# A change to a kernel

A Trainium2 kernel in Tile. Each change is traced through the code before it is run; then its result is given, and at the end why.

## The inputs

From the reference program:

~~~python
D_MODEL = 1024
BATCH = 1
SEQ = 512
DEPTH = 1
GRID_W = 64
CTX_LEN = 256
N_HEADS = 8
N_KV_HEADS = 2
HEAD_DIM = 128
ATTN_DIM = N_HEADS * HEAD_DIM
KV_DIM = N_KV_HEADS * HEAD_DIM
Q_BLOCK = 128
ROPE_THETA = 10000.0
ROPE_AXIS_DIM = HEAD_DIM // 2
SSM_DIM = 512
SSM_GROUP = 16
N_SSM_GROUPS = SSM_DIM // SSM_GROUP
SSM_STATE = 64
N_DIRECTIONS = 2
DT_MIN = 1e-3
DT_MAX = 1e-1
N_BRANCHES = 2
Q_END = ATTN_DIM
K_END = Q_END + KV_DIM
V_END = K_END + KV_DIM
U_END = V_END + SSM_DIM
D_IN = U_END + N_BRANCHES * D_MODEL
D_FF = 2816
CONV_W = 3
N_MOD = 6
EPS = 1e-6
kernel_name = 'hybrid_s5_gqa_convffn_dit_prefix'
~~~

The reference program's inputs, by name, type and shape:

~~~text
x: float32 [1, 512, 1024]
c: float32 [1, 1024]
ctx: float32 [1, 256, 1024]
c_ctx: float32 [1024]
w_mod: float32 [1, 1024, 6144]
b_mod: float32 [1, 6144]
norm1_w: float32 [1, 1024]
norm2_w: float32 [1, 1024]
w_in: float32 [1, 1024, 4096]
q_norm_w: float32 [1, 128]
k_norm_w: float32 [1, 128]
w_attn_br: float32 [1, 1024, 1024]
ssm_lambda_re: float32 [1, 2, 32, 64]
ssm_lambda_im: float32 [1, 2, 32, 64]
ssm_log_dt: float32 [1, 2, 32]
ssm_b_re: float32 [1, 2, 32, 64, 16]
ssm_b_im: float32 [1, 2, 32, 64, 16]
ssm_c_re: float32 [1, 2, 32, 16, 64]
ssm_c_im: float32 [1, 2, 32, 16, 64]
ssm_d: float32 [1, 512]
w_glu: float32 [1, 512, 2048]
w_out: float32 [1, 1024, 1024]
w_up: float32 [1, 1024, 5632]
conv_w: float32 [1, 3, 5632]
conv_b: float32 [1, 5632]
w_down: float32 [1, 2816, 1024]
final_norm_w: float32 [1024]
~~~

## The kernel

This version passes the check below.

~~~python
import math
from contextlib import ExitStack
import concourse.bass as bass
import concourse.tile as tile
from concourse import mybir
from concourse._compat import with_exitstack
from concourse.tile_scheduler import get_on_chip_tiles_written_by_instruction
F32 = mybir.dt.float32
F32R = mybir.dt.float32r
I32 = mybir.dt.int32
AF = mybir.ActivationFunctionType
OP = mybir.AluOpType
AX = mybir.AxisListType
D = 1024
KT = 8
L = 512
LC = 256
HEADS = 8
KVH = 2
HD = 128
REP = HEADS // KVH
NKEY = LC + L
NJ = 22
EPS = 1e-6
WR = 3
LOADS = "xxcww"
WU_V = ()
PO2 = 2
PO3 = 0
PAB2 = 2
WAB_V = ()
WO_V = (1, 3, 5, 7)
MODS_ATT = [[0], [1], [2], [3], [4], [5], [6], [7]]
NP = 8
NPT = 3
QN = 1
NGA = 8
FILL = [[("glu", 2 * i), ("glu", 2 * i + 1)] for i in range(4)] + [[]] * 4
MAGIC = 12582912.0
TWO_PI = 2.0 * math.pi
TWO_PI_LO = 6.283185005187988
PI_LO = 3.1415925025939941
C1 = 6.28125
C2 = 0.0019350051879882812
C3 = TWO_PI - C1 - C2
PV_BMOD, PV_N1, PV_N2, PV_FN = 0, 48, 56, 64
PV_QK, PV_C, PV_CW, PV_CB = 72, 74, 90, 222
PV_N = 266
CS_ID, CS_KA, CS_KB = 0, 128, 128 + 48
CS_E = 128 + 48 + 128
CS_D = CS_E + 2
CS_N = CS_D + 16
TC = 8
NC = (L + LC) // TC
NL = L // TC
@with_exitstack
def hybrid_layer_kernel(ctx: ExitStack, tc: tile.TileContext, io, out):
    nc = tc.nc
    V, A, G, T, S = nc.vector, nc.scalar, nc.gpsimd, nc.tensor, nc.sync
    sb = ctx.enter_context(tc.tile_pool(name="sb", bufs=1))
    phase = ExitStack()
    scr = phase.enter_context(tc.tile_pool(name="ssm", bufs=1))
    def tz(shape, tag, bufs=1, dt=F32):
        return tl(shape, tag, bufs, dt, scr)
    pp = ctx.enter_context(tc.tile_pool(name="pp", bufs=1, space=bass.MemoryType.PSUM))
    def tl(shape, tag, bufs=1, dt=F32, pool=None):
        return (pool or sb).tile([128] + list(shape), dt, tag=tag, name=tag, bufs=bufs)
    def t2(n=512):
        return tl([n], "tg", 4)
    SLOTS = {"x8": 2, "h8": 4, "c8": 2, "y8": 1, "w8": 2, "g12": 2, "k12": 1}
    def k8(tag, shape, dt=F32):
        return tl(shape, tag, SLOTS[tag], dt)
    def rows(tag, dt=F32R, alloc=k8):
        t = [alloc(tag, [4, 512], dt) for _ in range(2)]
        return [t[i // 4][:, i % 4] for i in range(8)]
    def bank(name="ps", tag="a"):
        return pp.tile([128, 512], F32, tag=tag, name=name, bufs=2)
    acts = {"load": None, "run": []}
    def nosync(ins, prev):
        tc.add_manual_dep(ins, prev.name, mybir.DependencyInfo(mybir.DependencyClass.NoSync, mybir.DependencyReason.DATA),
                          reason="order")
    def table(name):
        i = A.preload_act_table_set(name).ins
        for p in acts["run"]:
            nosync(i, p)
        acts["load"], acts["run"] = i, [i]
    def act(*a, **k):
        i = A.activation(*a, **k).ins
        nosync(i, acts["load"])
        acts["run"].append(i)
    def bank2(name="ps2"):
        return pp.tile([128, 2, 512], F32, tag="s", name=name, bufs=2)
    def f(x):
        return x.bitcast(F32)
    last = [None]
    def mm(ps, l, r, start, stop):
        last[0] = T.matmul(ps, l, r, start=start, stop=stop).ins
    def mm3(ps, l, r, start, stop):
        mm(ps, l[0], r[0], start, False)
        mm(ps, l[1], r[0], False, False)
        mm(ps, l[0], r[1], False, stop)
    def split(src, hi, lo, eng=V):
        A.copy(hi, src)
        eng.tensor_tensor(lo, src, f(hi), op=OP.subtract)
    def weight(src, shape, eng=G, to=None):
        h, l = to or (tl(shape, "wh", 2, F32R), tl(shape, "wl", 2, F32R))
        n, c = (shape[0], shape[1]) if len(shape) > 1 else (1, shape[0])
        step = max(1, 512 // c)
        for i in range(0, n, step):
            m = min(step, n - i)
            pieces = (src, h, l) if len(shape) == 1 else (src[:, i:i + m], h[:, i:i + m], l[:, i:i + m])
            r = tl([m, c] if len(shape) > 1 else [c], "wr", WR)
            S.dma_start(r, pieces[0])
            split(r, pieces[1], pieces[2], eng)
        return h, l
    def ap_of(base, dims, part=None):
        return bass.AP(tensor=base.tensor, offset=base.offset, ap=[base.ap[0]] + dims)
    def in_order():
        seen, last = set(), {}
        for i in list(nc.cur_bb.bb.instructions):
            for t in get_on_chip_tiles_written_by_instruction(i):
                if t.name in seen:
                    continue
                seen.add(t.name)
                p = last.get(t.tag)
                if p is not None and p.name != i.name:
                    nosync(i, p)
                last[t.tag] = i
    pv = tl([PV_N], "pv")
    S.dma_start(pv, io["pv"])
    sp = tz([96], "sp")
    S.dma_start(sp, io["sp"])
    sd = tl([4], "sd")
    cst = tl([CS_N], "cst")
    S.dma_start(cst, io["cst"])
    ident = cst[:, CS_ID:CS_ID + 128]
    ones = tl([128], "ones")
    G.memset(ones, 1.0)
    cc = tl([8], "cc")
    for i, val in enumerate([EPS, 0.5 * math.pi, MAGIC, 1.0, 0.0, 0.0, 1.0]):
        G.memset(cc[:, i:i + 1], val)
    eps, half_pi, magic, pick = cc[:, 0:1], cc[:, 1:2], cc[:, 2:3], cc[:, 3:7]
    wms = {}
    def load_wm():
        k = len(wms)
        if k < KT:
            wms[k] = k8("w8" if k & 2 else "g12", [KT, 256])
            S.dma_start(wms[k], io["wmA"][k])
    x = [None] * 8
    cx = k8("y8", [KT, LC])
    i = 0
    for what in LOADS:
        if what == "x":
            xt = k8("x8", [4, L])
            S.dma_start(xt, io["x"][:, 4 * i:4 * i + 4])
            x[4 * i:4 * i + 4] = [xt[:, j] for j in range(4)]
            i += 1
        elif what == "c":
            S.dma_start(cx, io["ctx"])
            S.dma_start(sd, io["sd"])
        else:
            load_wm()
    table("natural_log_exp_and_others")
    cs = tl([16], "cs")
    cin = pv[:, PV_C:PV_C + 16]
    act(cs, cin, AF.Exp, scale=-1.0)
    V.tensor_scalar(cs, cs, 1.0, None, op0=OP.add)
    V.reciprocal(cs, cs)
    V.tensor_tensor(cs, cs, cin, op=OP.mult)
    cz = tl([KT, 32], "cz")
    G.memset(cz, 0.0)
    V.tensor_copy(cz[:, :, 0:2], cs.rearrange("p (k m) -> p k m", m=2))
    sel = cst[:, CS_E:CS_E + 2]
    zt = tz([20, 32], "zt")
    zn = []
    def sm(name):
        zn.append(name)
        return zt[:, len(zn) - 1]
    def tt(o, a, b, op, eng=V):
        eng.tensor_tensor(o, a, b, op=op)
    lr, li, ld = sp[:, 0:32], sp[:, 32:64], sp[:, 64:96]
    dtt, ldt, mag, rho, ang = sm("dt"), sm("ldt"), sm("mag"), ld, sm("ang")
    act(dtt, ld, AF.Exp)
    tt(ldt, lr, dtt, OP.mult)
    act(mag, ldt, AF.Exp)
    act(rho, ldt, AF.Exp, scale=float(TC))
    tt(ang, li, dtt, OP.mult)
    def wrap(a, r, n):
        V.tensor_scalar(n, a, 1.0 / TWO_PI, MAGIC, op0=OP.mult, op1=OP.add)
        V.tensor_scalar(n, n, MAGIC, None, op0=OP.subtract)
        V.scalar_tensor_tensor(r, n, -C1, a, op0=OP.mult, op1=OP.add)
        V.scalar_tensor_tensor(r, n, -C2, r, op0=OP.mult, op1=OP.add)
        V.scalar_tensor_tensor(r, n, -C3, r, op0=OP.mult, op1=OP.add)
    z1, z2, ang8 = sm("n"), sm("n2"), sm("a8")
    r1, r8 = sm("r1"), sm("r8")
    wrap(ang, r1, z1)
    V.tensor_scalar(r1, r1, PI_LO, -PI_LO, op0=OP.min, op1=OP.max)
    table("silu_and_others")
    sn, co, ab = sm("sn"), sm("co"), sm("ab")
    act(sn, r1, AF.Sin)
    A.activation(ab, r1, AF.Abs)
    act(co, ab, AF.Sin, scale=-1.0, bias=half_pi)
    V.tensor_scalar(ang8, ang, float(TC), None, op0=OP.mult)
    wrap(ang8, r8, z2)
    fr, fhi, flo = sm("fr"), sm("fhi"), sm("flo")
    V.tensor_scalar(fr, r8, 1.0 / TWO_PI, None, op0=OP.mult)
    V.tensor_scalar(fhi, fr, 192.0, None, op0=OP.add)
    V.tensor_scalar(fhi, fhi, 192.0, None, op0=OP.subtract)
    tt(flo, fr, fhi, OP.subtract)
    pw = tz([8, 2, 32], "tab", 2)
    pf = tz([8, 2, 32], "tab", 2)
    tt(pw[:, 0, 0], mag, co, OP.mult)
    tt(pw[:, 0, 1], mag, sn, OP.mult)
    def cmul(o, a, b, n):
        c1, c2 = tz([8, 32], "bb", 2)[:, 0:n], tz([8, 32], "bb", 2)[:, 0:n]
        br, bi = (b[:, None, i].to_broadcast([128, n, 32]) for i in range(2))
        tt(c1, a[:, :, 0], br, OP.mult)
        tt(c2, a[:, :, 1], bi, OP.mult)
        tt(o[:, :, 0], c1, c2, OP.subtract)
        tt(c1, a[:, :, 0], bi, OP.mult)
        tt(c2, a[:, :, 1], br, OP.mult)
        tt(o[:, :, 1], c1, c2, OP.add)
    cmul(pw[:, 1:2], pw[:, 0:1], pw[:, 0], 1)
    cmul(pw[:, 2:4], pw[:, 0:2], pw[:, 1], 2)
    cmul(pw[:, 4:8], pw[:, 0:4], pw[:, 3], 4)
    den, nr, c1, c2 = sm("den"), sm("nr"), sm("c1"), sm("c2")
    tt(c1, lr, lr, OP.mult)
    tt(c2, li, li, OP.mult)
    tt(den, c1, c2, OP.add)
    V.reciprocal(den, den)
    V.tensor_scalar(nr, pw[:, 0, 0], 1.0, None, op0=OP.subtract)
    ni = pw[:, 0, 1]
    tt(c1, nr, lr, OP.mult)
    tt(c2, ni, li, OP.mult)
    tt(c1, c1, c2, OP.add)
    tt(pf[:, 0, 0], c1, den, OP.mult)
    tt(c1, ni, lr, OP.mult)
    tt(c2, nr, li, OP.mult)
    tt(c1, c1, c2, OP.subtract)
    tt(pf[:, 0, 1], c1, den, OP.mult)
    cmul(pf[:, 1:8], pw[:, 0:7], pf[:, 0], 7)
    ws, hs = tz([2, 32, 8], "ws"), tz([2, 32, 8], "hs")
    for o, i, up in ((ws, pf, 0), (hs, pw, 0)):
        iv = i.rearrange("p e r (c d) -> p d r c e", d=2)
        ov = o.rearrange("p r (c d) e -> p d r c e", d=2)
        A.copy(ov[:, 0], iv[:, 0])
        A.copy(ov[:, 1], iv[:, 1, :, :, ::-1])
    ka = cst[:, CS_KA:CS_KA + 48].rearrange("p (c a) -> p c a", c=8)
    kb = cst[:, CS_KB:CS_KB + 128].rearrange("p (c a) -> p c a", c=8)
    wa, wb = tz([32, 6], "wa"), tz([32, 16], "wb")
    for kk, w, n in ((ka, wa, 6), (kb, wb, 16)):
        def by_s(t):
            return t.rearrange("p (s c) a -> p s (c a)", s=4)
        kx = kk.rearrange("p c a -> p (c a)")[:, None].to_broadcast([128, 4, 8 * n])
        fh = fhi[:, :, None].to_broadcast([128, 32, n])
        fl = flo[:, :, None].to_broadcast([128, 32, n])
        ta, tq = tz([32, n], "p", 3), tz([32, n], "p", 3)
        A.copy(by_s(ta), kx)
        tt(tq, ta, fl, OP.mult)
        tt(ta, ta, fh, OP.mult)
        tt(w, ta, tq, OP.add)
        V.tensor_scalar(tq, ta, MAGIC, None, op0=OP.add)
        V.tensor_scalar(tq, tq, MAGIC, None, op0=OP.subtract)
        tt(w, w, tq, OP.subtract)
    table("natural_log_exp_and_others")
    def sum_squares(acc, src, i, last, ps):
        if i == 0:
            A.activation(acc, src, AF.Square)
            return
        sq = t2(acc.shape[1])
        A.activation(sq, src, AF.Square)
        if i < last:
            V.tensor_tensor(acc, acc, sq, op=OP.add)
        else:
            mm(ps, ones, acc, True, False)
            mm(ps, ones, sq, False, True)
    def rstd_of(ps, n, dst, scale, b):
        act(dst, ps, AF.Ln, scale=scale, bias=b)
        act(dst, dst, AF.Exp, scale=-0.5)
    def rstd_first(src, n):
        ps = bank("n1", "b")[:, :n]
        acc = tz([n], "p", 3)
        for k in range(KT):
            sum_squares(acc, src(k), k, KT - 1, ps)
        rs = tz([n], "rs" if n == L else "rsc")
        rstd_of(ps, n, rs, 1.0 / D, eps)
        return rs
    rs_x = rstd_first(lambda k: x[k], L)
    rs_c = rstd_first(lambda k: cx[:, k], LC)
    sc1b = tl([8], "sc1b")
    V.tensor_scalar(sc1b, pv[:, PV_BMOD + 8:PV_BMOD + 16], 1.0, None, op0=OP.add)
    am = tl([KT, 2], "am")
    shm = tl([KT, 2], "shm")
    hh, hl = rows("h8"), rows("h8")
    ch, cl = k8("c8", [KT, LC], F32R), k8("c8", [KT, LC], F32R)
    def vec_mat(ps, n, terms):
        for j, (l, r) in enumerate(terms):
            c = 32 * (j % 4)
            last[0] = T.matmul(ps[c:c + 32, 0:n], l, r, start=j < 4, stop=j >= len(terms) - 4, tile_position=(0, c)).ins
    def mod_sums(k):
        ps = bank("mod")
        vec_mat(ps, 256, [(cz[:, j], wms[k][:, j]) for j in range(KT)])
        row = tz([256], "bb", 2)
        V.tensor_copy(row, ps[:, 0:256])
        return ps, row
    def mod_turn(k, ps, row):
        for v in range(2):
            mm(ps[:, 256 + 2 * v:258 + 2 * v], row[:, 128 * v:128 * v + 128], sel, True, True)
        finish(k, ps[:, 256:258], ps[:, 258:260])
    def finish(k, sh, sc):
        V.scalar_tensor_tensor(am[:, k], sc, sc1b[:, k:k + 1],
                               pv[:, PV_N1 + k:PV_N1 + k + 1].to_broadcast([128, 2]), op0=OP.add, op1=OP.mult)
        V.tensor_scalar(shm[:, k], sh, pv[:, PV_BMOD + k:PV_BMOD + k + 1], None, op0=OP.add)
    ul = [bank2("ul") for _ in range(2)]
    uc = [bank("uc", "b") for _ in range(2)]
    sums = mod_sums(0)
    for k in range(KT):
        n = k
        wh, wl = weight(io["wu"][k], [512], V if n in WU_V else G)
        load_wm()
        load_wm()
        turning, sums = sums, mod_sums(k + 1) if k + 1 < KT else None
        mod_turn(k, *turning)
        for src, rs, hi, lo, m in ((x[k], rs_x, hh[k], hl[k], 0), (cx[:, k], rs_c, ch[:, k], cl[:, k], 1)):
            V.scalar_tensor_tensor(src, src, am[:, k, m:m + 1], rs, op0=OP.mult, op1=OP.mult)
            A.activation(hi, src, AF.Identity, bias=shm[:, k, m:m + 1])
            V.scalar_tensor_tensor(lo, src, shm[:, k, m:m + 1], f(hi), op0=OP.add, op1=OP.subtract)
        for s in range(4):
            sl = slice(128 * s, 128 * s + 128)
            w = (wh[:, sl], wl[:, sl])
            mm3(ul[s // 2][:, s % 2], w, (hh[k], hl[k]), n == 0, n == KT - 1)
            mm3(uc[s // 2][:, 256 * (s % 2):256 * (s % 2) + 256], w, (ch[:, k], cl[:, k]),
                n == 0 and s % 2 == 0, n == KT - 1 and s % 2 == 1)
    us_ = []
    dram = ctx.enter_context(tc.tile_pool(name="dram", bufs=1, space=bass.MemoryType.DRAM))
    for s in range(4):
        us = k8("g12", [TC, NC + NL])
        lat = ul[s // 2][:, s % 2].rearrange("p (c t) -> p t c", t=TC)[:, ::-1]
        A.copy(us[:, :, NL:NC], uc[s // 2][:, 256 * (s % 2):256 * (s % 2) + 256].rearrange("p (t c) -> p t c", t=TC))
        A.copy(us[:, :, 0:NL], lat)
        V.tensor_copy(us[:, :, NC:NC + NL], lat)
        ud = dram.tile([128, TC, NC + NL], F32, tag="ud", name="ud", bufs=4)
        S.dma_start(ud, us)
        us_.append(ud)
    def s5_u(s):
        u = tz([8, NC + NL], "u", 2)
        for t in range(TC):
            S.dma_start(u[16 * t:16 * t + 16], us_[s][:, t].rearrange("(j q) c -> q j c", j=8))
        return u
    y = k8("y8", [4, 512])
    wpad = tz([2, 8, 2, 16], "wpad")
    G.memset(wpad, 0.0)
    blocks, tabs = {}, {}
    def built(o, src, scal, s):
        def by(a):
            return scal[:, a, 8 * s:8 * s + 8, :, None].to_broadcast([128, 8, 8, 16])
        b = [src[:, a, :, None, :].to_broadcast([128, 8, 8, 16]) for a in range(2)]
        ov = [o[:, a].rearrange("p k (r q) -> p k r q", r=8) for a in range(2)]
        for a in range(2):
            t = tz([8, 8, 16], "t", 2)
            tt(ov[a], b[0], by(a), OP.mult)
            tt(t, b[1], by(1 - a), OP.mult)
            tt(ov[a], ov[a], t, OP.add if a else OP.subtract)
    def s5_build(s):
        bb, cb_ = tz([2, 8, 16], "bb", 2), tz([2, 8, 16], "bb", 2)
        S.dma_start(bb, io["sb"][s])
        S.dma_start(cb_, io["sc"][s])
        W, H = k8("k12", [2, 8, 128]), k8("w8", [2, 8, 128])
        built(W, bb, ws, s)
        for g in range(2):
            pa = slice(64 * g, 64 * g + 64)
            for ri in range(2):
                src = ap_of(W[pa, ri, 0, 0:], [[256, 4], [128 + 112, 2], [1, 16]])
                dst = ap_of(wpad[pa, ri, 0, g, 0:], [[64, 4], [32, 2], [1, 16]])
                A.activation(dst, src, AF.Copy, scale=-1.0 if ri else 1.0)
        built(H, cb_, hs, s)
        blocks[s] = W, H, cb_
    def s5_lags(s):
        W, H, cb_ = blocks[s]
        kps = bank("kps", "b")
        for o, n, terms in ((0, 112, [(H[:, ri], 16, ri, 1) for ri in range(2)]),
                            (112, 16, [(cb_[:, ri], 0, ri, d) for d in range(2) for ri in range(2)]),
                            (128, 112, [(H[:, ri], 0, ri, 0) for ri in range(2)])):
            for i, (m, c, ri, d) in enumerate(terms):
                for k in range(4):
                    T.matmul(kps[32 * k:32 * k + 32, o:o + n], wpad[:, ri, 2 * k + d].rearrange("p g q -> p (g q)"),
                             m[:, 2 * k + d, c:c + n], start=i == 0, stop=i == len(terms) - 1, tile_position=(0, 32 * k))
        lg = tz([240], "lg")
        A.copy(lg, kps[:, 0:240])
        V.scalar_tensor_tensor(lg[:, 112:128], cst[:, CS_D:CS_D + 16], sd[:, s:s + 1], lg[:, 112:128], op0=OP.mult, op1=OP.add)
        ldr = dram.tile([128, 240], F32, tag="ldr", name="ldr", bufs=4)
        S.dma_start(ldr, lg)
        tp = tz([8, 128], "tp")
        for r in range(TC):
            S.dma_start(tp[16 * r:16 * r + 16], ldr[:, 16 * r:16 * r + 128].rearrange("(j q) l -> q j l", j=8))
        blocks[s] = W, H, tp, s5_u(s)
    def turn(n):
        c = slice(4 * n, 4 * n + 4)
        wv, wq = tz([4, 6, 16], "t", 2), tz([4 * NC], "t", 2)
        tt(wv, wa[:, c, :, None].to_broadcast([128, 4, 6, 16]), wb[:, c, None, :].to_broadcast([128, 4, 6, 16]), OP.add)
        wv = wv.rearrange("p c a b -> p (c a b)")
        A.activation(wq, wv, AF.Identity, bias=magic)
        V.scalar_tensor_tensor(wv, wq, MAGIC, wv, op0=OP.subtract, op1=OP.subtract)
        A.activation(wq, wv, AF.Abs)
        tab = tz([2, 4 * NC], "tab", 2)
        act(tab[:, 0], wq, AF.Sin, scale=-TWO_PI_LO, bias=half_pi)
        act(tab[:, 1], wv, AF.Sin, scale=-TWO_PI_LO)
        tabs[n] = tab
    def s5_drive(s, h):
        W, H, tp, u = blocks[s]
        gp = bank2("gp")
        for k2 in range(2):
            k = 2 * h + k2
            gps = bank("gps", "b")
            for d in range(2):
                for ri in range(2):
                    i = 2 * d + ri
                    T.transpose(gps[:, 128 * i:128 * i + 128], W[:, ri, 2 * k + d], ident)
            gt = tz([4, 128], "gt", 2)
            A.copy(gt, gps.rearrange("p (i n) -> p i n", i=4))
            for d in range(2):
                c = slice(0, NC) if d else slice(NL, NL + NC)
                o = NC * (2 * k2 + d)
                for ri in range(2):
                    for g in range(2):
                        T.matmul(gp[64 * g:64 * g + 64, ri, o:o + NC], gt[:, 2 * d + ri, 64 * g:64 * g + 64],
                                 u[:, 2 * k + g, c], start=True, stop=True, tile_position=(0, 64 * g))
        return gp[:, :, 0:4 * NC]
    def s5_half(s, h, gv, y2):
        W, H, tp, u = blocks[s]
        tab = tabs.pop(2 * s + h)
        p1, p2, z = (tz([2, 4 * NC], "p", 3) for _ in range(3))
        tt(p1, gv, tab[:, None, 0].to_broadcast([128, 2, 4 * NC]), OP.mult)
        tt(p2, gv, tab[:, None, 1].to_broadcast([128, 2, 4 * NC]), OP.mult)
        tt(p1[:, 0], p1[:, 0], p2[:, 1], OP.add)
        tt(p1[:, 1], p2[:, 0], p1[:, 1], OP.subtract)
        for i in range(4):
            c = 8 * s + 4 * h + i
            o = slice(NC * i, NC * i + NC)
            for ri in range(2):
                zi, pi = z[:, ri, o], p1[:, ri, o]
                if i % 2:
                    zi, pi = zi[:, ::-1], pi[:, ::-1]
                V.tensor_tensor_scan(zi, rho[:, c:c + 1].to_broadcast([128, NC]), pi, 0.0, op0=OP.mult, op1=OP.add)
        q1, q2 = (t2().rearrange("p (r k c) -> p r k c", r=2, k=4) for _ in range(2))
        zv = z.rearrange("p r (k d c) -> p d r k c", d=2, c=NC)
        tv = tab.rearrange("p r (k d c) -> p d r k c", d=2, c=NC)
        for j, q in enumerate((q1, q2)):
            qv = q.rearrange("p r (k d) c -> p d r k c", d=2)
            for d in range(2):
                c = slice(1, 1 + NL) if d else slice(NC - NL - 1, NC - 1)
                tt(qv[:, d], zv[:, d, :, :, c], tv[:, d, j, None, :, c].to_broadcast([128, 2, 2, NL]), OP.mult)
        tt(q1[:, 0], q1[:, 0], q2[:, 1], OP.add)
        tt(q1[:, 1], q1[:, 1], q2[:, 0], OP.subtract)
        for k2 in range(2):
            k = 2 * h + k2
            o = slice(NL * k, NL * k + NL)
            for g in range(2):
                mm(y2[:, g, o], tp[:, 2 * k + g], u[:, 2 * k + g, NC:NC + NL], True, False)
            for d in range(2):
                for ri in range(2):
                    for g in range(2):
                        pa = slice(64 * g, 64 * g + 64)
                        T.matmul(y2[:, g, o], H[pa, ri, 2 * k + d], q1[pa, ri, 2 * k2 + d], start=False,
                                 stop=d + ri == 2, tile_position=(64 * g, 0))
    def s5_end(s, y2):
        ys = t2()
        A.copy(ys.rearrange("p (k g c) -> p g k c", k=4, g=2), y2[:, :, 0:4 * NL].rearrange("p g (k c) -> p g k c", k=4))
        yd = dram.tile([128, 8, NL], F32, tag="yd", name="yd", bufs=4)
        S.dma_start(yd, ys.rearrange("p (j c) -> p j c", j=8))
        for t in range(TC):
            S.dma_start(y[:, s, NL * t:NL * t + NL], yd[16 * t:16 * t + 16].rearrange("p j c -> j p c"))
    s5_build(0)
    s5_lags(0)
    turn(0)
    turn(1)
    def proj(src, i, tag="a", eng=G):
        w = weight(src[i], [KT, 128], eng)
        ps = bank("proj", tag)
        for k in range(KT):
            mm3(ps, (w[0][:, k], w[1][:, k]), (hh[k], hl[k]), k == 0, k == KT - 1)
        return ps
    rc, rsn = tl([512], "rc"), tl([512], "rsn")
    S.dma_start(rc, io["rope"][0])
    S.dma_start(rsn, io["rope"][1])
    def rope(ps, qk, o, t):
        w = pv[:, PV_QK + qk:PV_QK + qk + 1]
        V.scalar_tensor_tensor(o, ps, w, rc, op0=OP.mult, op1=OP.mult)
        for a, b in ((slice(0, 64), slice(64, 128)), (slice(64, 128), slice(0, 64))):
            V.scalar_tensor_tensor(t[a], ps[b], w[b], rsn[b], op0=OP.mult, op1=OP.mult)
        V.tensor_tensor(o, o, t, op=OP.add)
    kk = k8("g12", [2, KVH, NKEY], F32R)
    table("natural_log_exp_and_others")
    kh, kl = kk[:, 0], kk[:, 1]
    for g in range(KVH):
        w = weight(io["wk"][g], [KT, 128])
        for n, off in ((LC, 0), (L, LC)):
            ps = bank("kp")[:, :n]
            for k in range(KT):
                mm3(ps, (w[0][:, k], w[1][:, k]), (hh[k], hl[k]) if off else (ch[:, k], cl[:, k]), k == 0, k == KT - 1)
            ss = bank("kss")[:, :n]
            sq = t2()
            A.activation(sq[:, :n], ps, AF.Square)
            mm(ss, ones, sq[:, :n], True, True)
            kr = t2(n)
            if off:
                rope(ps, 1, kr, t2())
            else:
                A.mul(kr, ps, pv[:, PV_QK + 1:PV_QK + 2])
            rs = sq[:, :n]
            rstd_of(ss, n, rs, 1.0 / HD, eps)
            V.tensor_tensor(kr, kr, rs, op=OP.mult)
            split(kr, kh[:, g, off:off + n], kl[:, g, off:off + n])
    table("silu_and_others")
    for s in range(4):
        y2 = bank2("y2")
        s5_half(s, 0, s5_drive(s, 0), y2)
        gv = s5_drive(s, 1)
        if s < 3:
            turn(2 * s + 2)
            s5_build(s + 1)
        s5_half(s, 1, gv, y2)
        s5_end(s, y2)
        if s < 3:
            turn(2 * s + 3)
            s5_lags(s + 1)
    wv_ = [weight(io["wv"][i], [4, 256]) for i in range(2)]
    vv = k8("g12", [2, 6, 256], F32R)
    vh, vl = vv[:, 0], vv[:, 1]
    for j in range(6):
        ps = bank("vp")[:, :256]
        for k in range(KT):
            if j < 2:
                st_ = (ch[:, k, 128 * j:128 * j + 128], cl[:, k, 128 * j:128 * j + 128])
            else:
                st_ = (hh[k][:, 128 * j - 256:128 * j - 128], hl[k][:, 128 * j - 256:128 * j - 128])
            w = wv_[k // 4]
            mm3(ps, st_, (w[0][:, k % 4], w[1][:, k % 4]), k == 0, k == KT - 1)
        split(ps, vh[:, j], vl[:, j])
    ms = rows("x8", F32)
    for i in range(8):
        act(ms[i], proj(io["wgs"], i, "a"), AF.Tanh, scale=0.5)
    ga = rows("c8", F32)
    def gate_attn(i, eng):
        act(ga[i], proj(io["wga"], i, "a", eng), AF.Tanh, scale=0.5)
    for i in range(NGA):
        gate_attn(i, G)
    phase.close()
    phase = ExitStack()
    scr = phase.enter_context(tc.tile_pool(name="attn", bufs=1))
    mods = tl([4, KT], "mods")
    def more_mods(i, after):
        v, half = divmod(i, 2)
        ws2 = []
        for w in range(2):
            wm = tz([4, 512], "wmb", 2)
            nosync(S.dma_start(wm, io["wmB"][i, w]).ins, after)
            ws2 += [(cz[:, 4 * w + j], wm[:, j]) for j in range(4)]
        ps = bank("mods", "b")
        vec_mat(ps, 512, ws2)
        row = t2()
        A.copy(row, ps)
        for t in range(4):
            mm(ps[:, t:t + 1], row[:, 128 * t:128 * t + 128], sel[:, 0:1], True, True)
        o = PV_BMOD + 16 + 8 * v + 4 * half
        V.tensor_tensor(mods[:, v, 4 * half:4 * half + 4], ps[:, 0:4], pv[:, o:o + 4], op=OP.add)
    yh, yl = k8("w8", [4, 512], F32R), k8("w8", [4, 512], F32R)
    table("gelu_apprx_tanh_and_others")
    act(y, y, AF.Gelu_apprx_tanh)
    split(y, yh, yl)
    def glu(i):
        w = weight(io["wglu"][i], [4, 256])
        pa, pb = bank("ga"), bank("gb", "b")
        for p, o in ((pa, 0), (pb, 128)):
            for k in range(4):
                mm3(p, (w[0][:, k, o:o + 128], w[1][:, k, o:o + 128]), (yh[:, k], yl[:, k]), k == 0, k == 3)
        tb = t2()
        act(tb, pb, AF.Tanh, scale=0.5)
        V.scalar_tensor_tensor(tb, tb, 1.0, pa, op0=OP.add, op1=OP.mult)
        mv, tv = ms[i].rearrange("p (c t) -> p t c", t=TC), tb.rearrange("p (t c) -> p t c", t=TC)
        V.scalar_tensor_tensor(mv, mv, 1.0, tv, op0=OP.add, op1=OP.mult)
    table("exp_and_others")
    def newton_rsqrt(ps, o):
        xv, t = ps[:, 4:8], ps[:, 8:12]
        V.tensor_scalar(xv, ps[:, 0:4], EPS * HD, None, op0=OP.add)
        V.tensor_scalar(o.bitcast(I32), xv.bitcast(I32), -0.5, float(0x5f3759df), op0=OP.mult, op1=OP.add)
        for _ in range(3):
            V.tensor_tensor(t, xv, o, op=OP.mult)
            V.scalar_tensor_tensor(t, t, -0.5, o, op0=OP.mult, op1=OP.mult)
            V.scalar_tensor_tensor(o, t, 1.5, o, op0=OP.add, op1=OP.mult)
    def query(h):
        ps = proj(io["wq"], h, "b")
        sq = t2()
        A.activation(sq, ps, AF.Square)
        qr = t2()
        rope(ps, 0, qr, t2())
        qh, ql = tz([512], "qh", 2, F32R), tz([512], "ql", 2, F32R)
        split(qr, qh, ql)
        return qh, ql, sq
    def query_norm(qh, ql, sq):
        ssp = bank("qss")
        for b in range(4):
            mm(ssp[:, b:b + 1], sq[:, 128 * b:128 * b + 128], ones[:, 0:1], True, True)
        rq = tz([4], "rq", 2)
        newton_rsqrt(ssp, rq)
        return qh, ql, rq
    ah, al = [], []
    nxt = [query_norm(*query(0)), query_norm(*query(1))]
    for h in range(HEADS):
        g = h // REP
        if h % 4 == 0:
            for o, t in zip((ah, al), ("k12", "y8") if h < 4 else ("w8", "w8")):
                t = k8(t, [4, 512], F32R)
                o += [t[:, i] for i in range(4)]
        qh, ql, rq = nxt[h]
        P = [tz([NKEY], "P", NP) for _ in range(4)]
        sm_, nb = tz([4], "sum", 2), tz([4], "nb", 2)
        for b in range(4):
            sc_ = bank2("sc")
            qs = (qh[:, 128 * b:128 * b + 128], ql[:, 128 * b:128 * b + 128])
            mm3(sc_[:, 0], qs, (kh[:, g, 0:512], kl[:, g, 0:512]), True, True)
            mm3(sc_[:, 1, 0:256], qs, (kh[:, g, 512:768], kl[:, g, 512:768]), True, True)
            sv = sc_.rearrange("p a b -> p (a b)")[:, 0:NKEY]
            mx = sc_[:, 1, 256 + b:257 + b]
            V.tensor_reduce(mx, sv, axis=AX.X, op=OP.max)
            V.scalar_tensor_tensor(nb[:, b:b + 1], mx, -1.0, rq[:, b:b + 1], op0=OP.mult, op1=OP.mult)
            act(P[b], sv, AF.Exp, scale=rq[:, b:b + 1], bias=nb[:, b:b + 1], accum_out=sm_[:, b:b + 1])
            V.reciprocal(sm_[:, b:b + 1], sm_[:, b:b + 1])
            V.tensor_scalar(P[b], P[b], sm_[:, b:b + 1], None, op0=OP.mult)
        for kind, i in FILL[h]:
            glu(i) if kind == "glu" else gate_attn(i, G)
        if h + 2 < HEADS:
            nxt.append(query(h + 2))
        po = bank("po", "b")
        for j in range(6):
            tps = bank("tps")
            for b in range(4):
                T.transpose(tps[:, 128 * b:128 * b + 128], P[b][:, 128 * j:128 * j + 128], ident)
            pth, ptl = tz([512], "pth", NPT, F32R), tz([512], "ptl", NPT, F32R)
            split(tps, pth, ptl)
            vs = slice(128 * g, 128 * g + 128)
            mm3(po, (vh[:, j, vs], vl[:, j, vs]), (pth, ptl), j == 0, j == 5)
            if j == QN and h + 2 < HEADS:
                nxt[h + 2] = query_norm(*nxt[h + 2])
        split(po, ah[h], al[h])
        for i in MODS_ATT[h]:
            more_mods(i, last[0])
    g1, sh2, sc2, g2 = (mods[:, v] for v in range(4))
    mh, ml = rows("h8"), rows("h8")
    for i in range(8):
        tg = t2()
        w = weight(io["wab"][i], [KT, 128], V if i in WAB_V else G)
        if i < PAB2:
            if i % 2 == 0:
                pab2 = bank2("pab2")
            ps = pab2[:, i % 2]
        else:
            ps = bank("pab")
        for k in range(KT):
            mm3(ps, (w[0][:, k], w[1][:, k]), (ah[k], al[k]), k == 0, k == KT - 1)
        V.scalar_tensor_tensor(tg, ga[i], 1.0, ps, op0=OP.add, op1=OP.mult)
        V.scalar_tensor_tensor(tg, tg, 2.0, ms[i], op0=OP.mult, op1=OP.add)
        split(tg, mh[i], ml[i])
    g1q, a2 = tl([KT], "g1q"), tl([KT], "a2")
    V.tensor_scalar(g1q, g1, 0.25, None, op0=OP.mult)
    V.scalar_tensor_tensor(a2, sc2, 1.0, pv[:, PV_N2:PV_N2 + 8], op0=OP.add, op1=OP.mult)
    phase.close()
    scr = ctx.enter_context(tc.tile_pool(name="tail", bufs=1))
    x1, xts = [], []
    for i in range(2):
        xt = k8("x8", [4, L])
        xts.append(xt)
        S.dma_start(xt, io["x"][:, 4 * i:4 * i + 4])
        x1 += [xt[:, j] for j in range(4)]
    room = []
    for tag, n in (("g12", 3), ("g12", 3), ("w8", 2), ("w8", 2), ("k12", 3), ("y8", 2), ("c8", 2)):
        t = k8(tag, [n, KT, 128], F32R)
        room += [t[:, i] for i in range(n)]
    wos = []
    for i in range(8):
        wos.append(weight(io["wo"][i], [KT, 128], V if i in WO_V else G, (room[2 * i], room[2 * i + 1])))
    halves = [slice(0, 256), slice(256, 512)]
    sps = bank("n2", "b")
    accs = tz([512], "accs")
    rs2 = t2()
    t8 = lambda tag, shape, dt: tz(shape, tag, 4, dt)
    fh, fl = rows("t8", alloc=t8), rows("t8", alloc=t8)
    table("natural_log_exp_and_others")
    po2 = [None]
    def out_proj(i, c):
        if (c.start == 0 and i < PO2) or (c.start > 0 and i < PO3):
            if i % 2 == 0:
                po2[0] = bank2("po2")
            ps = po2[0][:, i % 2, :256]
        else:
            ps = bank("po2")[:, :256]
        for k in range(KT):
            mm3(ps, (wos[i][0][:, k], wos[i][1][:, k]), (mh[k][:, c], ml[k][:, c]), k == 0, k == KT - 1)
        V.scalar_tensor_tensor(x1[i][:, c], ps, g1q[:, i:i + 1], x1[i][:, c], op0=OP.mult, op1=OP.add)
        sum_squares(accs[:, c], x1[i][:, c], i, 7, sps[:, c])
    def norm2(c):
        rstd_of(sps[:, c], 256, rs2[:, c], 1.0 / D, eps)
        for k in range(KT):
            t = t2(256)
            V.scalar_tensor_tensor(t, x1[k][:, c], a2[:, k:k + 1], rs2[:, c], op0=OP.mult, op1=OP.mult)
            acts["run"].append(A.activation(fh[k][:, c], t, AF.Identity, bias=sh2[:, k:k + 1]).ins)
            V.scalar_tensor_tensor(fl[k][:, c], t, sh2[:, k:k + 1], f(fh[k][:, c]), op0=OP.add, op1=OP.subtract)
    for c in halves:
        for i in range(8):
            out_proj(i, c)
        norm2(c)
    table("silu_and_others")
    acth, actl = [], []
    for tag, n in (("w8", 4), ("c8", 4), ("h8", 4), ("h8", 4), ("g12", 6)):
        for o in (acth, actl):
            t = k8(tag, [n, 512], F32R)
            o += [t[:, i] for i in range(n)]
    for j in range(NJ):
        zs = []
        ws2 = [weight(io["wup"][j, half], [KT, 128]) for half in range(2)]
        if j < 2:
            both = bank2("up2")
            for c in halves:
                for half, w in enumerate(ws2):
                    for k in range(KT):
                        mm3(both[:, half, c], (w[0][:, k], w[1][:, k]), (fh[k][:, c], fl[k][:, c]), k == 0, k == KT - 1)
        for half, w in enumerate(ws2):
            if j < 2:
                ps = both[:, half]
            else:
                ps = bank("up")
                for k in range(KT):
                    mm3(ps, (w[0][:, k], w[1][:, k]), (fh[k], fl[k]), k == 0, k == KT - 1)
            i = half * NJ + j
            cw = [pv[:, PV_CW + 44 * t + i:PV_CW + 44 * t + i + 1] for t in range(3)]
            z = tz([512], "zc", 4)
            A.activation(z, ps, AF.Identity, scale=cw[1], bias=pv[:, PV_CB + i:PV_CB + i + 1])
            V.scalar_tensor_tensor(z[:, 1:512], ps[:, 0:511], cw[0], z[:, 1:512], op0=OP.mult, op1=OP.add)
            V.scalar_tensor_tensor(z[:, 0:511], ps[:, 1:512], cw[2], z[:, 0:511], op0=OP.mult, op1=OP.add)
            zs.append(z)
        sg = t2()
        act(sg, zs[1], AF.Silu)
        G.tensor_tensor(sg, sg, zs[0], op=OP.mult)
        split(sg, acth[j], actl[j])
    fps = bank("fn", "b")
    accs = tz([512], "accs")
    table("natural_log_exp_and_others")
    rsf = t2()
    for i in range(8):
        ws2 = []
        for q in range(3):
            n = (8, 8, 6)[q]
            if i == 7 and q != 1:
                both = [t8("t8", [16, 128], F32R) for _ in range(2)]
            to = None if i < 7 else [b[:, 8 * (q % 2):8 * (q % 2) + n] for b in both]
            w = weight(io["wdn"][i][:, 8 * q:8 * q + n], [n, 128], G, to)
            ws2 += [(w[0][:, k], w[1][:, k]) for k in range(n)]
            if i < 7:
                if q == 0:
                    ps = bank("down")
                for j in range(8 * q, 8 * q + n):
                    mm3(ps, ws2[j], (acth[j], actl[j]), j == 0, j == NJ - 1)
        for c in [slice(0, 512)] if i < 7 else halves:
            if i == 7:
                ps = bank("down")
                for j in range(NJ):
                    mm3(ps[:, c], ws2[j], (acth[j][:, c], actl[j][:, c]), j == 0, j == NJ - 1)
            V.scalar_tensor_tensor(x1[i][:, c], ps[:, c], g2[:, i:i + 1], x1[i][:, c], op0=OP.mult, op1=OP.add)
            sum_squares(accs[:, c], x1[i][:, c], i, 7, fps[:, c])
            A.mul(x1[i][:, c], x1[i][:, c], pv[:, PV_FN + i:PV_FN + i + 1])
            if i == 7:
                rstd_of(fps[:, c], 256, rsf[:, c], 1.0 / D, eps)
                for q in range(8):
                    (G if q % 3 == 1 else V).tensor_tensor(x1[q][:, c], x1[q][:, c], rsf[:, c], op=OP.mult)
                    if q % 2:
                        S.dma_start(out[:, q - 1:q + 1, c], xts[q // 4][:, q % 4 - 1:q % 4 + 1, c])
    in_order()
def _layout(i):
    import numpy as np
    def cols(a):
        return a.reshape(-1, 128).T
    a = {k: np.asarray(v) for k, v in i.items()}
    dt = a["x"].dtype
    io = {}
    io["x"] = a["x"][0].T.reshape(8, 128, L).transpose(1, 0, 2)
    io["ctx"] = a["ctx"][0].reshape(32, 8, D)[:, ::-1].transpose(2, 1, 0).reshape(8, 128, LC).transpose(1, 0, 2)
    perm = np.concatenate([np.arange(0, HD, 2), np.arange(1, HD, 2)])
    qn, kn = a["q_norm_w"][0], a["k_norm_w"][0]
    cond = np.stack([cols(a["c"][0]), cols(a["c_ctx"])], 2).reshape(128, 16)
    io["pv"] = np.concatenate([
        cols(a["b_mod"][0]), cols(a["norm1_w"][0]), cols(a["norm2_w"][0]), cols(a["final_norm_w"]),
        np.stack([qn[perm], kn[perm]], 1), cond,
        np.concatenate([cols(a["conv_w"][0, t]) for t in range(3)], 1), cols(a["conv_b"][0])], 1)
    def pairs(v):
        v = v.reshape(2, 4, 4, 2, 64, *v.shape[3:])
        r = tuple(range(5, v.ndim))
        return v.transpose(3, 4, 1, 2, 0, *r).reshape(128, 32, *v.shape[5:])
    full = lambda v: np.broadcast_to(v[:, :, None], (2, 32, 64))
    io["sp"] = np.concatenate([pairs(a["ssm_lambda_re"][0]), pairs(a["ssm_lambda_im"][0]),
                               pairs(full(a["ssm_log_dt"][0]))], 1)
    bl = lambda re, im: np.stack([re, im], 1).reshape(128, 2, 4, 8, -1).transpose(2, 0, 1, 3, 4)
    io["sb"] = bl(pairs(a["ssm_b_re"][0]), pairs(a["ssm_b_im"][0]))
    cre, cim = (pairs(a[n][0].transpose(0, 1, 3, 2)) for n in ("ssm_c_re", "ssm_c_im"))
    io["sc"] = bl(cre, cim)
    io["sd"] = a["ssm_d"][0].reshape(4, 128).T
    up_a, up_b = np.arange(6), np.arange(16)
    ka = np.array([up_a, up_a[::-1]] * 4, dt) * 16
    kb = np.array([up_b, up_b[::-1]] * 4, dt)
    io["cst"] = np.concatenate([np.eye(128, dtype=dt), np.broadcast_to(ka.reshape(1, -1), (128, 48)),
                                np.broadcast_to(kb.reshape(1, -1), (128, 128)),
                                np.tile(np.eye(32, dtype=dt)[:, :2], (4, 1)), np.tile(np.eye(16, dtype=dt), (8, 1))], 1)
    rows, colp = np.divmod(np.arange(L), 64)
    inv = (np.float32(10000.0) ** (-np.arange(0, 64, 2, dtype=np.float32) / np.float32(64))).astype(np.float32)
    an = np.concatenate([rows.astype(np.float32)[None] * inv[:, None], colp.astype(np.float32)[None] * inv[:, None]], 0)
    c_, s_ = np.cos(an), np.sin(an)
    io["rope"] = np.stack([np.concatenate([c_, c_], 0), np.concatenate([s_, -s_], 0)]).astype(dt)
    wm = a["w_mod"][0].reshape(8, 128, 6, 8, 128)
    io["wmA"] = wm[:, :, 0:2].transpose(3, 1, 0, 2, 4).reshape(8, 128, 8, 256)
    io["wmB"] = wm[:, :, 2:].reshape(2, 4, 128, 8, 512).transpose(3, 0, 2, 1, 4)
    w = a["w_in"][0]
    q, k, v, u, gs = w[:, :1024], w[:, 1024:1280], w[:, 1280:1536], w[:, 1536:2048], w[:, 2048:]
    def tiles(m, n=128):
        return m.reshape(m.shape[0] // 128, 128, m.shape[1] // n, n).transpose(2, 1, 0, 3)
    io["wq"] = tiles(q.reshape(D, HEADS, HD)[:, :, perm].reshape(D, -1))
    io["wk"] = tiles(k.reshape(D, KVH, HD)[:, :, perm].reshape(D, -1))
    io["wv"] = v.reshape(2, 4, 128, 256).transpose(0, 2, 1, 3)
    io["wu"] = u.reshape(8, 128, 512)
    io["wga"], io["wgs"] = tiles(gs[:, :D]), tiles(gs[:, D:])
    io["wab"], io["wo"] = tiles(a["w_attn_br"][0]), tiles(a["w_out"][0])
    wg = a["w_glu"][0].reshape(4, 128, 2, 8, 128)
    io["wglu"] = wg.transpose(3, 1, 0, 2, 4).reshape(8, 128, 4, 256)
    io["wup"] = tiles(a["w_up"][0]).reshape(2, NJ, 128, 8, 128).transpose(1, 0, 2, 3, 4)
    io["wdn"] = tiles(a["w_down"][0])
    return {k: np.ascontiguousarray(v) for k, v in io.items()}
def kernel(**inputs):
    import numpy as np
    import concourse.bacc as _bacc
    from concourse.bass_utils import run_bass_kernel_spmd as _run
    arrays = _layout(inputs)
    nc = _bacc.Bacc("TRN2", target_bir_lowering=False, num_devices=1, dynamic_dma_scratch_size=1024)
    io = {n: nc.dram_tensor(n, v.shape, mybir.dt.from_np(v.dtype), kind="ExternalInput").ap() for n, v in arrays.items()}
    out = nc.dram_tensor("out", (128, KT, L), F32, kind="ExternalOutput").ap()
    with tile.TileContext(nc, schedule_with_timeline_sim=True) as tc:
        hybrid_layer_kernel(tc, io, out)
    r = _run(nc, [arrays], core_ids=[0])
    got = np.asarray(r.results[0]["out"])
    return np.ascontiguousarray(got.transpose(1, 0, 2).reshape(D, L).T)[None]
~~~

## The check

Each version is built for the chip and then run in the instruction-level simulator with its race detector on. The run must end, and the outputs must be finite and agree with the reference within bounds. A version can fail by a data race, a semaphore race, a deadlock, NaN or inf, wrong values, a read of memory that it has not written, or a refusal by the build. The simulator fills memory that was never written with NaN and refuses most reads of bytes that still belong to an earlier tile. Tile gives a tile its slot at its first write; tiles of one tag take their slots in the order in which the code first writes them, while other ready work may be reordered; a deadlock over slots is found when the kernel is built.

## Change 1, to the kernel above

~~~diff
--- before.py
+++ after.py
@@ -30,12 +30,9 @@
 PAB2 = 2
 WAB_V = ()
 WO_V = (1, 3, 5, 7)
-MODS_ATT = [[0], [1], [2], [3], [4], [5], [6], [7]]
 NP = 8
-NPT = 3
-QN = 1
-NGA = 8
-FILL = [[("glu", 2 * i), ("glu", 2 * i + 1)] for i in range(4)] + [[]] * 4
+NPT = 2
+NGA = 4
 MAGIC = 12582912.0
 TWO_PI = 2.0 * math.pi
 TWO_PI_LO = 6.283185005187988
@@ -92,9 +89,13 @@
         return pp.tile([128, 2, 512], F32, tag="s", name=name, bufs=2)
     def f(x):
         return x.bitcast(F32)
-    last = [None]
+    last, pinned = [None], [False]
+    def pe(ins):
+        if pinned[0]:
+            nosync(ins, last[0])
+        last[0] = ins
     def mm(ps, l, r, start, stop):
-        last[0] = T.matmul(ps, l, r, start=start, stop=stop).ins
+        pe(T.matmul(ps, l, r, start=start, stop=stop).ins)
     def mm3(ps, l, r, start, stop):
         mm(ps, l[0], r[0], start, False)
         mm(ps, l[1], r[0], False, False)
@@ -296,7 +297,7 @@
     def vec_mat(ps, n, terms):
         for j, (l, r) in enumerate(terms):
             c = 32 * (j % 4)
-            last[0] = T.matmul(ps[c:c + 32, 0:n], l, r, start=j < 4, stop=j >= len(terms) - 4, tile_position=(0, c)).ins
+            pe(T.matmul(ps[c:c + 32, 0:n], l, r, start=j < 4, stop=j >= len(terms) - 4, tile_position=(0, c)).ins)
     def mod_sums(k):
         ps = bank("mod")
         vec_mat(ps, 256, [(cz[:, j], wms[k][:, j]) for j in range(KT)])
@@ -549,17 +550,22 @@
     phase = ExitStack()
     scr = phase.enter_context(tc.tile_pool(name="attn", bufs=1))
     mods = tl([4, KT], "mods")
-    def more_mods(i, after):
-        v, half = divmod(i, 2)
+    def mods_load(i):
         ws2 = []
         for w in range(2):
             wm = tz([4, 512], "wmb", 2)
-            nosync(S.dma_start(wm, io["wmB"][i, w]).ins, after)
+            nosync(S.dma_start(wm, io["wmB"][i, w]).ins, last[0])
             ws2 += [(cz[:, 4 * w + j], wm[:, j]) for j in range(4)]
+        return ws2
+    def mods_row(ws2):
         ps = bank("mods", "b")
         vec_mat(ps, 512, ws2)
         row = t2()
         A.copy(row, ps)
+        return row
+    def mods_turn(i, row):
+        v, half = divmod(i, 2)
+        ps = bank("modt")
         for t in range(4):
             mm(ps[:, t:t + 1], row[:, 128 * t:128 * t + 128], sel[:, 0:1], True, True)
         o = PV_BMOD + 16 + 8 * v + 4 * half
@@ -568,17 +574,22 @@
     table("gelu_apprx_tanh_and_others")
     act(y, y, AF.Gelu_apprx_tanh)
     split(y, yh, yl)
-    def glu(i):
-        w = weight(io["wglu"][i], [4, 256])
-        pa, pb = bank("ga"), bank("gb", "b")
-        for p, o in ((pa, 0), (pb, 128)):
+    def glu_w(i):
+        return weight(io["wglu"][i], [4, 256])
+    def glu(i, w):
+        out = []
+        for o in (128, 0):
+            p = bank("glu", "b")
             for k in range(4):
                 mm3(p, (w[0][:, k, o:o + 128], w[1][:, k, o:o + 128]), (yh[:, k], yl[:, k]), k == 0, k == 3)
-        tb = t2()
-        act(tb, pb, AF.Tanh, scale=0.5)
-        V.scalar_tensor_tensor(tb, tb, 1.0, pa, op0=OP.add, op1=OP.mult)
-        mv, tv = ms[i].rearrange("p (c t) -> p t c", t=TC), tb.rearrange("p (t c) -> p t c", t=TC)
-        V.scalar_tensor_tensor(mv, mv, 1.0, tv, op0=OP.add, op1=OP.mult)
+                if k == 3 and o:
+                    tb = t2()
+                    act(tb, p, AF.Tanh, scale=0.5)
+                elif k == 3:
+                    V.scalar_tensor_tensor(tb, tb, 1.0, p, op0=OP.add, op1=OP.mult)
+                    mv, tv = ms[i].rearrange("p (c t) -> p t c", t=TC), tb.rearrange("p (t c) -> p t c", t=TC)
+                    V.scalar_tensor_tensor(mv, mv, 1.0, tv, op0=OP.add, op1=OP.mult)
+                yield
     table("exp_and_others")
     def newton_rsqrt(ps, o):
         xv, t = ps[:, 4:8], ps[:, 8:12]
@@ -588,63 +599,122 @@
             V.tensor_tensor(t, xv, o, op=OP.mult)
             V.scalar_tensor_tensor(t, t, -0.5, o, op0=OP.mult, op1=OP.mult)
             V.scalar_tensor_tensor(o, t, 1.5, o, op0=OP.add, op1=OP.mult)
-    def query(h):
-        ps = proj(io["wq"], h, "b")
+    def query_w(h):
+        return weight(io["wq"][h], [KT, 128])
+    def query(h, w):
+        ps = bank("proj", "b")
+        for k in range(KT):
+            mm3(ps, (w[0][:, k], w[1][:, k]), (hh[k], hl[k]), k == 0, k == KT - 1)
+            if k < KT - 1:
+                yield
         sq = t2()
         A.activation(sq, ps, AF.Square)
         qr = t2()
         rope(ps, 0, qr, t2())
         qh, ql = tz([512], "qh", 2, F32R), tz([512], "ql", 2, F32R)
         split(qr, qh, ql)
-        return qh, ql, sq
-    def query_norm(qh, ql, sq):
+        qs[h] = qh, ql, sq
+        yield
+    def query_norm(h):
+        qh, ql, sq = qs[h]
         ssp = bank("qss")
         for b in range(4):
             mm(ssp[:, b:b + 1], sq[:, 128 * b:128 * b + 128], ones[:, 0:1], True, True)
         rq = tz([4], "rq", 2)
         newton_rsqrt(ssp, rq)
-        return qh, ql, rq
+        qs[h] = qh, ql, rq
+    def gate(i, w):
+        ps = bank("proj", "b")
+        for k in range(KT):
+            mm3(ps, (w[0][:, k], w[1][:, k]), (hh[k], hl[k]), k == 0, k == KT - 1)
+            if k == KT - 1:
+                act(ga[i], ps, AF.Tanh, scale=0.5)
+            yield
+    def scores(h, b):
+        g = h // REP
+        qh, ql, rq = qs[h]
+        if b == 0:
+            Ps[h] = []
+            sums[h] = tz([4], "sum", 2), tz([4], "nb", 2)
+        sm_, nb = sums[h]
+        sc_ = bank2("sc")
+        qb = (qh[:, 128 * b:128 * b + 128], ql[:, 128 * b:128 * b + 128])
+        mm3(sc_[:, 0], qb, (kh[:, g, 0:512], kl[:, g, 0:512]), True, True)
+        mm3(sc_[:, 1, 0:256], qb, (kh[:, g, 512:768], kl[:, g, 512:768]), True, True)
+        sv = sc_.rearrange("p a b -> p (a b)")[:, 0:NKEY]
+        mx = sc_[:, 1, 256:257]
+        V.tensor_reduce(mx, sv, axis=AX.X, op=OP.max)
+        V.scalar_tensor_tensor(nb[:, b:b + 1], mx, -1.0, rq[:, b:b + 1], op0=OP.mult, op1=OP.mult)
+        P = tz([NKEY], "P", NP)
+        act(P, sv, AF.Exp, scale=rq[:, b:b + 1], bias=nb[:, b:b + 1], accum_out=sm_[:, b:b + 1])
+        V.reciprocal(sm_[:, b:b + 1], sm_[:, b:b + 1])
+        V.tensor_scalar(P, P, sm_[:, b:b + 1], None, op0=OP.mult)
+        Ps[h].append(P)
+    def turned(h, j):
+        tps = bank("tps")
+        for b in range(4):
+            pe(T.transpose(tps[:, 128 * b:128 * b + 128], Ps[h][b][:, 128 * j:128 * j + 128], ident).ins)
+        pth, ptl = tz([512], "pth", NPT, F32R), tz([512], "ptl", NPT, F32R)
+        split(tps, pth, ptl)
+        return pth, ptl
+    def values(h, j, po, pt):
+        g = h // REP
+        vs = slice(128 * g, 128 * g + 128)
+        mm3(po, (vh[:, j, vs], vl[:, j, vs]), pt, j == 0, j == 5)
+    def steps(gen, n):
+        for _ in range(n):
+            next(gen, None)
+    qs, Ps, sums = {}, {}, {}
     ah, al = [], []
-    nxt = [query_norm(*query(0)), query_norm(*query(1))]
+    for h in range(2):
+        steps(query(h, query_w(h)), KT)
+    for h in range(2):
+        query_norm(h)
+    for i in range(NGA, 6):
+        w = weight(io["wga"][i], [KT, 128])
+        gen = gate(i, w)
+        for b in range(2):
+            scores(0, 2 * (i - NGA) + b)
+            steps(gen, KT // 2)
+    wf = query_w(2)
+    pinned[0] = True
+    turns = None
     for h in range(HEADS):
-        g = h // REP
         if h % 4 == 0:
             for o, t in zip((ah, al), ("k12", "y8") if h < 4 else ("w8", "w8")):
                 t = k8(t, [4, 512], F32R)
                 o += [t[:, i] for i in range(4)]
-        qh, ql, rq = nxt[h]
-        P = [tz([NKEY], "P", NP) for _ in range(4)]
-        sm_, nb = tz([4], "sum", 2), tz([4], "nb", 2)
-        for b in range(4):
-            sc_ = bank2("sc")
-            qs = (qh[:, 128 * b:128 * b + 128], ql[:, 128 * b:128 * b + 128])
-            mm3(sc_[:, 0], qs, (kh[:, g, 0:512], kl[:, g, 0:512]), True, True)
-            mm3(sc_[:, 1, 0:256], qs, (kh[:, g, 512:768], kl[:, g, 512:768]), True, True)
-            sv = sc_.rearrange("p a b -> p (a b)")[:, 0:NKEY]
-            mx = sc_[:, 1, 256 + b:257 + b]
-            V.tensor_reduce(mx, sv, axis=AX.X, op=OP.max)
-            V.scalar_tensor_tensor(nb[:, b:b + 1], mx, -1.0, rq[:, b:b + 1], op0=OP.mult, op1=OP.mult)
-            act(P[b], sv, AF.Exp, scale=rq[:, b:b + 1], bias=nb[:, b:b + 1], accum_out=sm_[:, b:b + 1])
-            V.reciprocal(sm_[:, b:b + 1], sm_[:, b:b + 1])
-            V.tensor_scalar(P[b], P[b], sm_[:, b:b + 1], None, op0=OP.mult)
-        for kind, i in FILL[h]:
-            glu(i) if kind == "glu" else gate_attn(i, G)
-        if h + 2 < HEADS:
-            nxt.append(query(h + 2))
+        fill = query(h + 2, wf) if h + 2 < HEADS else gate(h, wf)
+        wm = mods_load(h)
+        wg = glu_w(h)
         po = bank("po", "b")
+        pt = [None] * 6
         for j in range(6):
-            tps = bank("tps")
-            for b in range(4):
-                T.transpose(tps[:, 128 * b:128 * b + 128], P[b][:, 128 * j:128 * j + 128], ident)
-            pth, ptl = tz([512], "pth", NPT, F32R), tz([512], "ptl", NPT, F32R)
-            split(tps, pth, ptl)
-            vs = slice(128 * g, 128 * g + 128)
-            mm3(po, (vh[:, j, vs], vl[:, j, vs]), (pth, ptl), j == 0, j == 5)
-            if j == QN and h + 2 < HEADS:
-                nxt[h + 2] = query_norm(*nxt[h + 2])
+            pt[j] = turned(h, j)
+            if j < 3:
+                steps(fill, (3, 3, 2)[j])
+                if j == 1 and turns is not None:
+                    mods_turn(*turns)
+            if j == 3:
+                gl = glu(h, wg)
+                if h + 1 < HEADS:
+                    wf = query_w(h + 3) if h + 3 < HEADS else weight(io["wga"][h + 1], [KT, 128])
+            if j:
+                values(h, j - 1, po, pt[j - 1])
+            if j < 4 and h + 1 < HEADS:
+                scores(h + 1, j)
+            if j == 3:
+                steps(gl, 4)
+            elif j == 4:
+                steps(gl, 4)
+                if h + 2 < HEADS:
+                    query_norm(h + 2)
+            elif j == 5:
+                turns = h, mods_row(wm)
+        values(h, 5, po, pt[5])
         split(po, ah[h], al[h])
-        for i in MODS_ATT[h]:
-            more_mods(i, last[0])
+    pinned[0] = False
+    mods_turn(*turns)
     g1, sh2, sc2, g2 = (mods[:, v] for v in range(4))
     mh, ml = rows("h8"), rows("h8")
     for i in range(8):
~~~

### Trace

**Step 1. The hunks.**
- Constants: `MODS_ATT`, `QN`, `FILL` go; `NPT` 3→2, `NGA` 8→4.
- `pe`: while `pinned[0]` is set, each PE instruction gets a NoSync edge from the previous one; used by `mm`, `vec_mat` and `turned`.
- `more_mods` becomes `mods_load` (tag `wmb`, 2), `mods_row` (PSUM tag `b`, row in `tg`) and `mods_turn` (PSUM tag `a`).
- `glu` becomes a generator with both banks in `b`; reads `yh`, `yl`, updates `ms[i]`.
- `query` and `gate` become generators (PSUM `b`); `query_norm` uses `a`; `scores` uses `s`, `P`, `sum`, `nb`; `turned` uses `a`, `pth`, `ptl`.
- The head loop is rebuilt: `scores` runs one head ahead, `glu(h)` and one modulation piece run in each head, and gates 4 to 7 move into attention.
- Unchanged inside the loop: the `ah`, `al` allocation, `("k12", "y8") if h < 4 else ("w8", "w8")`.

**Step 2. Names.** `scores` closes over `sums`, which the modulation loop also used. `qs, Ps, sums = {}, {}, {}` rebinds it before the first call. The `out` inside `glu` is local to the generator, so the kernel's `out` survives. `MODS_ATT`, `QN` and `FILL` have no reader left.

**Step 3. Generator counts.** `query` yields after k=0..6, and its eighth `next` runs k=7 and the tail. The steps 3+3+2 give 8. `gate` yields 8 times. `glu` yields 4 times for o=128 and 4 for o=0; the calls at j=3 and j=4 consume 8, with the Tanh at the fourth and the update of `ms[i]` at the eighth. Nothing is left unfinished.

**Step 4. Weights meet users?** `wf=query_w(2)` serves head 0. Head 4 at j=3 loads `query_w(7)` for head 5's `query(7)`. Head 5 loads `wga[6]`, used by `gate(6)` in head 6; head 6 loads `wga[7]`. With gates 0–3 earlier and 4, 5 in the prelude, all eight are made. Tags `wh` and `wl` have 2 slots: `wf` and `wg` are live at head start; `wf` is finished at j=2, so the load at j=3 takes its slot; `wg` is finished at j=4, before the next `glu_w`. That fits.

**Step 5. `tg`, 4 slots.** The prelude holds `sq` of query 0 while query 1 takes `sq`, `qr` and `t`: four. In a head, the previous row is read at j=1 by `mods_turn`, before the query tail at j=2 takes three; `tb` at j=3 makes four; the row at j=5 comes after `sq` was read at j=4. That fits exactly.

**Step 6. `pth`, 2 slots.** `turned(h, j)` needs the slot of pair j-2, last read by `values(h, j-2)` in iteration j-1, earlier in the PE chain. At a head boundary `values(h, 5)` precedes `turned(h+1, 0)`. This closes. `P` with 8 slots holds heads h and h+1 only, and head h's four end with the j=5 transposes. `qh`, `ql` and `rq` hold heads h+1 and h+2 when the third would be written, since `scores(h, 3)` ran during head h-1.

**Step 7. PSUM.** In `b`, `fill` is first written at j=0 and `po` at j=1; `fill` is drained at j=2; the glu banks follow at j=3 and j=4 and the modulation bank at j=5, beside `po`. No more than two are live, provided the previous `po` is drained by `split(po, ah[h], al[h])`. In `a`, each bank is drained by later VectorE or ScalarE work. `mx` at column 256 of bank 1 lies beyond the 256 score columns and is written before it is read. GpSimd gains no PSUM operand.

**Step 8. Can that drain always run?** It writes `ah[h]` and `al[h]`, so those tiles need slots. For h=0..3 they sit in `k12` and `y8`. `k12` last held `W` of the S5 blocks, whose readers are done; `y8` held `y`, whose last reader is `split(y, yh, yl)`. Both are free.

For h=4 the tiles come from `w8`, where `SLOTS` says 2. Who holds `w8` then? `yh, yl = k8("w8", [4, 512], F32R), k8("w8", [4, 512], F32R)` takes both slots before attention. They are freed after their last reader, which is `mm3(p, ..., (yh[:, k], yl[:, k]), ...)` in `glu`.

Before the change `FILL` put the eight glus two per head into heads 0 to 3, so `yh` and `yl` were dead before `split(po, ah[4], al[4])`. Now `gl = glu(h, wg)` is one per head:
- head 3 runs glu 3;
- head 4 runs glu 4 at j=3, 4, then reaches `split(po, ah[4], al[4])`, the first write of both new `w8` tiles;
- heads 5, 6, 7 still have glu 5, 6, 7 to run, and each reads `yh` and `yl`.

So at the end of head 4 two `w8` tiles are wanted while two are live with readers ahead.

**Step 9. Could heads 5 to 7 run first and free them?** The first write is `A.copy(ah[4], po)`; blocked, it leaves `po` of head 4 in one `b` slot. Head 5's `fill` takes the other at j=0 and still holds it at j=1, because steps 3+3 leave k=6, 7 for j=2. At j=1 `values(5, 0, ...)` is the first write of the new `po` in `b`: no slot is free. With `pinned[0]` true, every later PE instruction of head 5, `fill`'s k=6 and `glu(5)` among them, follows those matmuls. Even without the pin, `in_order` makes first writes in `b` follow code order, so glu 5's bank cannot pass `po` of head 5.

The circle: `split(po, ah[4], ...)` waits for a `w8` slot; that waits for glu 7; that waits on the PE chain behind `values(5, 0)`; that waits for a `b` slot held by `po` of head 4, freed only by the split. Nothing breaks it on any schedule.

**Step 10. Remaining places.** `h8`: `hh` and `hl` now live to `gate(7)` in head 7, and `mh`, `ml` are first written after the loop, so that closes. `c8`: the second `ga` tile is first written at gate 4, with no competitor in between. `wmb`: two tiles per head, read at j=5 before the next load. The Trainium skill's ScalarE page lists tanh in `exp_and_others`, so the gates moved there are served. SBUF use falls with `NPT`.

**Step 11. Weighing.** Index, generator and PSUM checks hold. The one fault is the `w8` tag: the glus were spread over all eight heads while heads 4 to 7 still place their outputs in the slots of `yh` and `yl`. It is independent of timing and would be met while slots are being assigned, before any value is computed. The forecast is a slot deadlock found at the build.

Verdict before the run: it deadlocks (chance of passing: 3 in 100).

### Result

The version deadlocked.

~~~text
DeadlockException: Deadlock detected!
Tile x8_5087 (needed by I-5088, InstDMACopy from kernel.py::743) is waiting for a slot of tag 'x8' (without tag= or offset=, a tile's tag is its name) of pool 'sb' (bufs=2); all of that tag's slots are held by x8_2128, x8_2129.
Tile wh_4249 (needed by I-4253, InstTensorCopy from kernel.py::104) is waiting for a slot of tag 'wh' (without tag= or offset=, a tile's tag is its name) of pool 'sb' (bufs=2); all of that tag's slots are held by wh_3995, wh_4112.
Tile wr_4372 (needed by I-4373, InstDMACopy from kernel.py::114) is waiting for a slot of tag 'wr' (without tag= or offset=, a tile's tag is its name) of pool 'sb' (bufs=3); all of that tag's slots are held by wr_4251, wr_4255, wr_4368.
Tile w8_3852 (needed by I-4106, InstTensorCopy from kernel.py::104) is waiting for a slot of tag 'w8' (without tag= or offset=, a tile's tag is its name) of pool 'sb' (bufs=2); all of that tag's slots are held by w8_2569, w8_2570.
Tile po_4122 (needed by I-4181, InstMatmult from kernel.py::98) is waiting for a slot of tag 'b' of pool 'pp' (bufs=2); all of that tag's slots are held by po_3868, proj_4132.
If the tiles on a line above must be live at the same time, raise bufs= for their tag or give some of them another tag.
  line 913, in kernel: with tile.TileContext(nc, schedule_with_timeline_sim=True) as tc:
~~~

## Trying a fix

Steps 8 and 9 found it: `w8_3852` is `ah[4]`'s tile, `w8_2569` and `w8_2570` are `yh` and `yl`, and `po_4122` waits behind `po_3868` and `proj_4132`. The repair must finish all eight glus before head 4's `split`; SBUF has little room for separate outputs.

~~~diff
--- before.py
+++ after.py
@@ -677,4 +677,6 @@
             scores(0, 2 * (i - NGA) + b)
             steps(gen, KT // 2)
+    for i in range(3):
+        steps(glu(i, glu_w(i)), 8)
     wf = query_w(2)
     pinned[0] = True
@@ -687,5 +689,5 @@
         fill = query(h + 2, wf) if h + 2 < HEADS else gate(h, wf)
         wm = mods_load(h)
-        wg = glu_w(h)
+        wg = glu_w(h + 3) if h < 5 else None
         po = bank("po", "b")
         pt = [None] * 6
@@ -697,5 +699,5 @@
                     mods_turn(*turns)
             if j == 3:
-                gl = glu(h, wg)
+                gl = glu(h + 3, wg) if h < 5 else iter(())
                 if h + 1 < HEADS:
                     wf = query_w(h + 3) if h + 3 < HEADS else weight(io["wga"][h + 1], [KT, 128])
~~~

Glus 0 to 2 finish before the loop and 3 to 7 in heads 0 to 4, so the last readers of `yh` and `yl` precede, in the PE chain, `values(4, 5, ...)`, whose result `split(po, ah[4], al[4])` reads. The prelude's glus are not pinned and need one `b` bank, one `tg` tile and one weight pair at a time. Heads 5 to 7 only lose demands. No tile is added, so space stays the same. A hidden second fault elsewhere in the rebuilt loop remains the main risk. Chance of passing: 85 in 100.

The patched version passed the check.

The patched version passed, not run on a chip: with glu 7 in head 4, the slots of `yh` and `yl` come free before `ah[4]` is written. The patch cures the fault. It gives up the glu filler in heads 5 to 7, and three glus precede the pinned loop. "The repair must finish all eight glus before head 4's `split`" is too strong: output tiles outside `w8` would also break the circle.

## Why change 1 failed

The deciding rule, from the message and the code: when all of its tag's slots are held, a tile's first write waits until one of them is released, and a slot is released only after the last use of the tile in it.

In the first kernel the same `"w8", "w8"` allocation was safe because `FILL` ran all eight glus in heads 0 to 3, before the outputs of heads 4 to 7 took the two slots.

On a chip. The build stops while the instructions are being ordered, so no program exists and nothing reaches a chip.

The trace in hindsight. The forecast of a slot deadlock was right. Step 8 decided it: it asked who still holds `w8` when head 4 writes its output, and counted glu 5, 6 and 7 as readers ahead. Step 9 then named the second link, the `b` banks; it holds as well.

The failing run confirms that the cycle is met while the build assigns slots; it settles nothing about values, tables or races, since that version was not run. The patched version went through the whole check, and no second fault showed.

To carry over. When a change spreads the readers of a long-lived tile over more loop trips, list every tile of its tag first written in those trips and look for uses of the tiles in its slots that come later in the code than the first write of each. Where there are any, check whether those uses wait for the blocked write, be it through a bank it keeps from being drained, another slot or an order between instructions. If they do for every slot of the tag, nothing can free a slot; if they do not, the write only waits.
